# A change to a kernel

A Trainium2 kernel in Tile. Each change is traced through the code before it is run; then its result is given, and at the end why.

## The inputs

From the reference program:

~~~python
D_MODEL = 1024
BATCH = 1
SEQ = 2048
DEPTH = 1
CONV_WIDTH = D_MODEL
CONV_K = 3
N_Q_HEADS = 16
N_KV_HEADS = 4
HEAD_DIM = 64
ATTN_WIDTH = N_Q_HEADS * HEAD_DIM
KV_WIDTH = N_KV_HEADS * HEAD_DIM
WINDOW = 128
BLOCK = 128
N_BRANCHES = 2
EPS = 1e-6
NEG_INF = -1e30
IN_SIZES = (CONV_WIDTH, CONV_WIDTH, CONV_WIDTH, CONV_WIDTH,
            ATTN_WIDTH, KV_WIDTH, KV_WIDTH, ATTN_WIDTH,
            N_BRANCHES * D_MODEL)
IN_COLS = sum(IN_SIZES)
SPLIT_POINTS = tuple(int(c) for c in np.cumsum(IN_SIZES)[:-1])
kernel_name = "hybrid_shortconv_swa_sink_gated_block"
_drawn_inputs = setup_inputs
def setup_inputs(seed: int = 0) -> dict:
    key = jax.random.key(seed)
    ks = jax.random.split(key, 12)
    f32 = jnp.float32
    x = jax.random.normal(ks[0], (BATCH, SEQ, D_MODEL), f32)
    norm_g = 1.0 + 0.05 * jax.random.normal(ks[1], (DEPTH, D_MODEL), f32)
    w_in = jax.random.normal(ks[2], (DEPTH, D_MODEL, IN_COLS), f32) * D_MODEL ** -0.5
    conv_w = jax.random.normal(ks[3], (DEPTH, CONV_K, CONV_WIDTH), f32) * CONV_K ** -0.5
    q_norm_g = 1.0 + 0.05 * jax.random.normal(ks[4], (DEPTH, HEAD_DIM), f32)
    k_norm_g = 1.0 + 0.05 * jax.random.normal(ks[5], (DEPTH, HEAD_DIM), f32)
    sinks = 0.5 * jax.random.normal(ks[6], (DEPTH, N_Q_HEADS), f32)
    w_conv_out = jax.random.normal(ks[7], (DEPTH, CONV_WIDTH, D_MODEL), f32) * CONV_WIDTH ** -0.5
    w_attn_out = jax.random.normal(ks[8], (DEPTH, ATTN_WIDTH, D_MODEL), f32) * ATTN_WIDTH ** -0.5
    gate_b = 0.02 * jax.random.normal(ks[9], (DEPTH, N_BRANCHES * D_MODEL), f32)
    w_out = jax.random.normal(ks[10], (DEPTH, D_MODEL, D_MODEL), f32) * D_MODEL ** -0.5
    return {"x": x, "norm_g": norm_g, "w_in": w_in, "conv_w": conv_w,
            "q_norm_g": q_norm_g, "k_norm_g": k_norm_g, "sinks": sinks,
            "w_conv_out": w_conv_out, "w_attn_out": w_attn_out,
            "gate_b": gate_b, "w_out": w_out}
def setup_inputs(seed=0):
    import zlib
    import numpy as np
    out = dict(_drawn_inputs(seed))
    spreads = {}
    factors = {'q_norm_g': 8.0, 'k_norm_g': 8.0, 'sinks': 200.0, 'gate_b': 8.0}
    for name, (base, spread) in spreads.items():
        noise = np.random.default_rng([zlib.crc32(name.encode()), seed]).standard_normal(out[name].shape)
        drawn = base * np.exp(spread * noise) if base else spread * noise
        out[name] = __import__('jax').numpy.asarray(drawn.astype(out[name].dtype))
    for name, factor in factors.items():
        out[name] = (out[name] * factor).astype(out[name].dtype)
    return out
~~~

## The kernel

This version passes the check below. Parts that the changes do not touch are left out, as marked.

~~~python
from contextlib import ExitStack
import concourse.bass as bass
import concourse.tile as tile
from concourse import mybir
from concourse.masks import make_identity
from concourse._compat import with_exitstack
F32 = mybir.dt.float32
F32R = mybir.dt.float32r
I32 = mybir.dt.int32
AF = mybir.ActivationFunctionType
ALU = mybir.AluOpType
AX = mybir.AxisListType
P = 128
D = 1024
KC = D // P
T = 1024
H = 512
HB = H // P
NB = T // P
NH = 16
NKV = 4
G = NH // NKV
HD = 64
UC = 256
KP = KC // 2
# ... lines 26 to 32 left out
KV_BIG, W_FROM = 2, 10
W_LOADS = 0
KV_ORDER = 0
N_TAP, N_B = 3 * KC, 2 * KC
C_B, C_Q, C_K = N_TAP, N_TAP + N_B, N_TAP + N_B + 1
C_G = C_K + 1
C_S = C_G + KC
NC = C_S + NKV * 4
COL_V, COL_B, COL_C, COL_Z = 0, 1024, 2048, 3072
COL_Q, COL_K, COL_VV, COL_ZA = 4096, 5120, 5376, 5632
COL_GA, COL_GB = 6656, 7680
LH, UH = slice(0, HD), slice(HD, P)
QUADS = [slice(32 * k, 32 * k + 32) for k in range(4)]
# ... lines 46 to 51 stand in the diff
def block_kernel(
    ctx: ExitStack,
    tc: tile.TileContext,
    x: bass.AP,
# ... lines 56 to 72 stand in the diff
    rawpool = ctx.enter_context(tc.tile_pool(name="rawpool", bufs=2))
    big = ctx.enter_context(tc.tile_pool(name="big", bufs=19))
    upool = ctx.enter_context(tc.tile_pool(name="upool", bufs=2))
    small = ctx.enter_context(tc.tile_pool(name="small", bufs=12))
    ps_x = ctx.enter_context(tc.tile_pool(name="ps_x", bufs=2, space=bass.MemoryType.PSUM))
    ps_y = ctx.enter_context(tc.tile_pool(name="ps_y", bufs=1, space=bass.MemoryType.PSUM))
    ps_s = ctx.enter_context(tc.tile_pool(name="ps_s", bufs=1, space=bass.MemoryType.PSUM))
    ps_m = ctx.enter_context(tc.tile_pool(name="ps_m", bufs=3, space=bass.MemoryType.PSUM))
    dram = ctx.enter_context(tc.tile_pool(name="dram", bufs=1, space=bass.MemoryType.DRAM))
    def slot(shape, dt, name):
        return big.tile(shape, dt, tag="big", name=name)
    def optile(name, shape=(P, 2, H), dt=F32R):
        return oppool.tile(list(shape), dt, tag="op", name=name)
    def bank(name):
        return ps_x.tile([P, H], F32, tag="x", name=name)
    def mbank(name):
        return ps_m.tile([P, HB, P], F32, tag="m", name=name)
    ET = mybir.EngineType
    ctx.enter_context(tc.manual_schedule(
        engines={ET.PE, ET.Activation, ET.DVE, ET.Pool, ET.SP}))
    q2d = [[dram.tile([P, 2 * NB, 2, 2, HD], F32, name=f"q2d{t}_{j}") for j in range(NKV)]
           for t in range(NT)]
    kd = [dram.tile([NKV, P, 2, T], F32, name=f"kd{t}") for t in range(NT)]
    vd = dram.tile([NKV, HD, S // HD + 2, P], F32, name="vd")
# ... lines 97 to 102 stand in the diff
        return slice(q * H, (q + 1) * H)
    cols = consts.tile([P, NC], F32, name="cols")
    nc.scalar.dma_start(cols, consts_in)
    zero = slot([P, H], F32R, "zero")
    zf = zero.bitcast(F32)
    nc.vector.memset(zf, 0.0)
    seen = small.tile([P, 1], F32, tag="sx", bufs=4, name="seen")
# ... lines 110 to 112 left out
    ones = slot([P, P], F32, "ones")
    nc.gpsimd.memset(ones, 1.0)
    mask_f = slot([P, 2, HD], F32, "mask_f")
# ... lines 116 to 125 left out
    nsink_r = consts.tile([P, NKV, 2, 2], F32, name="nsink_r")
    gqk = consts.tile([P, 1], F32, name="gqk")
    hbias = consts.tile([P, 2 * KC], F32, name="hbias")
    def zero_prev():
        for j in range(NKV):
            nc.gpsimd.dma_start(vd[j, :, 0:2].rearrange("k n d -> k (n d)"), zf[LH, 0 : 2 * P])
# ... lines 132 to 139 left out
    def tap(i, c):
        return cols[:, i * KC + c : i * KC + c + 1]
    halo = consts.tile([P, KC, 2], F32, name="halo")
    class Woven:
# ... lines 144 to 150 left out
        def chain(self, *steps):
            left = list(steps)
            def step():
                left.pop(0)()
            self.steps.extend([step] * len(steps))
# ... lines 156 to 170 left out
    def rsqrt(a, n, name, src, scale, then):
# ... lines 172 to 174 left out
        steps = [
            lambda: ts(out=a, in0=src, scalar1=scale, scalar2=EPS, op0=ALU.mult, op1=ALU.add),
            lambda: ts(out=t.bitcast(I32), in0=a.bitcast(I32), scalar1=1, scalar2=None,
                       op0=ALU.logical_shift_right),
            lambda: ts(out=r.bitcast(I32), in0=t.bitcast(I32), scalar1=-1, scalar2=RSQRT_MAGIC,
                       op0=ALU.mult, op1=ALU.add)]
        for _ in range(3):
            steps += [
                lambda: nc.vector.tensor_tensor(out=t, in0=r, in1=r, op=ALU.mult),
                lambda: stt(out=t, in0=t, scalar=-0.5, in1=a, op0=ALU.mult, op1=ALU.mult),
                lambda: stt(out=r, in0=t, scalar=1.5, in1=r, op0=ALU.add, op1=ALU.mult)]
        return vec.chain(*steps, lambda: then(r))
    def split(hi, lo, src):
        nc.scalar.copy(hi, src)
        return vec.tensor_tensor(out=lo, in0=src, in1=hi.bitcast(F32), op=ALU.subtract)
    def add(o, a, b, eng=None):
        return (eng or vec).tensor_tensor(out=o, in0=a, in1=b, op=ALU.add)
    def sub(o, a, b, eng=None):
        return (eng or vec).tensor_tensor(out=o, in0=a, in1=b, op=ALU.subtract)
    def mul(o, a, b, eng=None):
        return (eng or vec).tensor_tensor(out=o, in0=a, in1=b, op=ALU.mult)
    plan, raws, ready, used, todo = [], {}, [], [0], []
    WRING, RAWS = 8, 4
# ... lines 198 to 214 stand in the diff
        n, h = divmod(i, 2)
        kind, srcs, key = plan[n]
        if n not in raw_of:
            raw_of[n] = rawpool.tile(
                [P, 2, 2, H], F32, tag="raw", name="w" + "_".join(str(i) for i in key) + "_raw")
        both = raw_of[n]
        if kind == "R":
            raw = both[:, h]
            for p in range(2):
                nc.sync.dma_start(raw[:, p], srcs[(2 * h + p) * P : (2 * h + p + 1) * P])
                for c in FIRST_X.get((i, p), ()):
# ... lines 226 to 234 stand in the diff
            w, c0 = srcs
            nc.sync.dma_start(raw, w[c0 // UC, h].rearrange("r (j c) -> r j c", c=UC))
        raws[i] = raw
        rawlive[0] += 1
    def ahead_loads():
        n = todo[0][0] if todo else len(ready)
        while len(raws) < min(2 * len(plan), 2 * n + 4) and rawlive[0] < RAWS:
            load_half()
    def wpair(name):
        return [wpool.tile([P, KP * UC], F32R, tag="w", name=f"{name}{i}") for i in "hl"]
    def pieces_of(n):
        kind, srcs, key = plan[n]
        name = "w" + "_".join(str(i) for i in key)
        w = {}
        def two(hi, lo, src):
            return (lambda: nc.scalar.copy(hi, src),
                    lambda: vec.tensor_tensor(
                        out=lo, in0=src, in1=hi.bitcast(F32), op=ALU.subtract))
        if kind == "R":
            return w, []
        if kind in "SP":
            def pair(h, m1, m2, nm):
                hi, lo = (v.rearrange("p (i j c) -> p i j c", i=2, c=P) for v in wpair(f"{name}_{nm}"))
                for i, m in enumerate((m1, m2)):
                    w[m] = (hi[:, i], lo[:, i])
                raw = raws[2 * n]
                return two(hi, lo, raw[:, h] if summed else raw[:, :, h])
            summed = []
            if kind == "P":
                return w, [(2, 2 * h, lambda h=h: pair(h, (h, 0), (h, 1), f"p{h}")) for h in range(2)]
            def single():
                hl = wpool.tile([P, 2, KP, P], F32R, tag="w", name=f"{name}_d")
                w[4] = (hl[:, 0], hl[:, 1])
                return two(hl[:, 0], hl[:, 1], raws[2 * n + 1][:, 1, 1])
# ... lines 269 to 276 stand in the diff
                return (lambda: None, f)
            def of_sums(*args):
                summed[0]()
                return pair(*args)
            return w, [(2, 0, lambda: pair(0, 1, 2, "a")), (1, 0, single), (0, 0, sums),
                       (2, 0, lambda: of_sums(0, 6, 5, "s")), (2, 2, lambda: of_sums(1, 3, 7, "t"))]
        def part(p):
            hi, lo = (v.rearrange("p (j c) -> p j c", c=UC) for v in wpair(f"{name}_{p}"))
            w[p] = (hi, lo)
            return two(hi, lo, raws[2 * n + p])
        return w, [(2, 0, lambda: part(0)), (2, 2, lambda: part(1))]
    def open_prep():
        n = len(ready)
        if n >= len(plan):
            return False
        w, pieces = pieces_of(n)
        ready.append(w)
        todo.extend((n, i) + p for i, p in enumerate(pieces))
        return True
    def piece():
# ... lines 297 to 299 left out
        need = [2 * n + i] if plan[n][0] in "TP" else [2 * n, 2 * n + 1][: 1 + min(i, 1)]
# ... lines 301 to 306 left out
    def force(n, m):
        while m not in ready[n]:
            ab = piece()
            assert ab is not None, (plan[n], m, live)
            for f in ab:
                f()
    def unit(key):
        n = used[0]
        assert plan[n][2] == key, (plan[n][2], key)
        while len(ready) <= n:
            open_prep()
        used[0] += 1
        return n
    Y = ps_y.tile([P, H], F32, tag="y", name="Y")
# ... lines 321 to 323 left out
    def product(ps, u, n, ops, start):
        force(u, n)
        hi, lo = ready[u][n]
        for j in range(KP):
            b = ops[n][j]
            for i, (w, m) in enumerate(((hi, 0), (hi, 1), (lo, 0))):
                nc.tensor.matmul(
                    ps, lhsT=w[:, j, :], rhs=b[:, m, :],
                    start=start and j == 0 and i == 0, stop=j == KP - 1 and i == 2,
# ... lines 333 to 338 left out
    def sunit(key, ops, fin, two=False):
        u = unit(key)
        nm = "_".join(str(i) for i in key)
        xb = bank(f"X{nm}")
        product(xb, u, 1, ops, True)
        nc.scalar.copy(Y, xb)
        yield
        if two:
            product(xb, u, 2, ops, False)
            fin(0, 0, xb)
            yield
        vb = bank(f"V{nm}")
        product(vb, u, 5, ops, True)
        s5 = spare(f"s5{nm}")
        nc.scalar.copy(s5, vb)
        yield
        product(Y, u, 6, ops, False)
        add(vb, s5, Y)
        yield
        if not two:
            product(xb, u, 2, ops, False)
            fin(0, 0, xb)
            yield
        product(Y, u, 7, ops, False)
        fin(1, 1, (Y, s5))
        yield
        product(vb, u, 3, ops, False)
        fin(0, 1, vb)
        yield
        product(Y, u, 4, ops, False)
        fin(1, 0, Y)
        yield
    def qunit(key, ops, fin):
        u = unit(key)
        nm = "_".join(str(i) for i in key)
        for q in range(2):
            for i in range(2):
                ps = bank(f"Q{nm}_{i}_{q}")
                for p in range(2):
                    force(u, (i, p))
                    hi, lo = ready[u][i, p]
                    for j in range(KP):
                        b = ops[B_AT[p, q]][j]
                        for k, (w, m) in enumerate(((hi, 0), (hi, 1), (lo, 0))):
                            nc.tensor.matmul(
                                ps, lhsT=w[:, j, :], rhs=b[:, m, :],
                                start=p == 0 and j == 0 and k == 0, stop=p == 1 and j == KP - 1 and k == 2)
                    if p:
                        fin(i, q, ps)
                        live[0] -= 2 * q
                    yield
    def kv_by_token(places, banks):
        for blocks, chunks, last in places:
            for c in chunks:
                hi, lo = ready[c // 4][c // 2 % 2]
# ... lines 394 to 418 left out
    def x_load(t, b, eng):
        xt = optile(f"x{t}_{b}", (P, D), F32)
# ... lines 421 to 423 left out
    def x_square(xt, ss, i, junk=None):
# ... lines 425 to 444 left out
    def op_split(t, m, j, src, ops):
        o = new_op(f"h{t}", m, j, ops)
        split(o[:, 0], o[:, 1], src)
# ... lines 448 to 452 left out
    def third(c, st):
        raw = st["raw"]
        sub(raw[c - 1, 1], raw[c, 1], raw[c - 1, 1])
    def norm_r(t, c, st):
        x_norm(st["raw"][c, 1], c, st["rb"][1])
    def first_sum(j, st):
        raw = st["raw"]
        sub(raw[2 * j, 0], raw[2 * j, 1], raw[2 * j, 0])
    def second_sum(j, st):
        raw = st["raw"]
        sub(raw[2 * j, 0], raw[2 * j + 1, 1], raw[2 * j, 0])
    def last_sum(j, st, to=None):
        raw = st["raw"]
        o = st.setdefault("t4", {})[j] = raw[2 * j, 0] if to is None else to
        sub(o, raw[2 * j + 1, 0], raw[2 * j, 0])
    def form(t, m, j, st):
        raw = st["raw"]
        src = {8: (0, 1), 1: (0, 0), 2: (1, 0), 3: (1, 1), 5: (0, 0), 6: (0, 0), 7: (0, 1)}.get(m)
        op_split(t, m, j, raw[2 * j + src[0], src[1]] if src else st["t4"][j], st["ops"])
    tick = [0]
    at = {}
    def put(n, f):
        at.setdefault(max(n, tick[0] + 1), []).append(f)
    def run(gen):
        while True:
            tick[0] += 1
            if next(gen, gen) is gen:
                tick[0] -= 1
                return
            ahead_loads()
            hi, lo = (piece() if tick[0] >= W_FROM else None) or (None, None)
            if hi:
                hi()
            fs = at.pop(tick[0], [])
            for f in fs[:3]:
                f()
            if lo:
                lo()
            for f in fs[3:]:
                f()
            vec.some(WOVEN)
# ... lines 494 to 499 left out
    class KV:
# ... lines 501 to 517 left out
        def values(self, n):
            rooted[n // 2]()
            for b in (2 * n, 2 * n + 1):
                v = slot([P, NKV, 2, HD], F32R, f"v0_{b}")
                src = self.banks[b][:, UC:].rearrange("p (j d) -> p j d", d=HD)
# ... lines 523 to 546 left out
    def k_out(t, i, q, pt):
        nm = f"k{t}_{i}_{q}"
        hi, lo = slot([P, H], F32R, f"{nm}_h"), slot([P, H], F32R, f"{nm}_l")
# ... lines 550 to 559 left out
    def head_reduce(sq, ss, n):
        vec.tensor_reduce(
            out=ss[:, n * 8 : (n + 1) * 8], in_=sq.rearrange("p (h d) -> p h d", d=HD), axis=AX.X, op=ALU.add)
# ... lines 563 to 566 left out
    def squares_sum(a, name):
        got = small.tile([P, 32], F32, tag="sm", name=f"{name}_g")
        both = small.tile([P, 32], F32, tag="sm", name=f"{name}_b")
        av = a.rearrange("p (m s) -> p s m", s=2)
        for k in range(4):
            nc.scalar.copy(got[QUADS[k]], av[QUADS[k ^ 1], k % 2])
        return both, [
            lambda k=k: nc.vector.tensor_tensor(
                out=both[QUADS[k]], in0=av[QUADS[k], k % 2], in1=got[QUADS[k]], op=ALU.add)
            for k in range(4)]
    def fin_q(t, j):
# ... lines 578 to 580 left out
        def fin(i, q, val):
            nm = f"q{t}_{j}_{i}_{q}"
            qt = slot([P, H], F32, f"{nm}_t")
            into(qt, val)
            wait = QWAIT if (t, j) == (0, 0) else 0
            if wait:
                put(tick[0] + wait, lambda: parts(i, q, qt))
            else:
                parts(i, q, qt)
            def sums():
                if by_pe:
                    pt = turn4(qt, f"pt{nm}")
                else:
                    pt = mbank(f"pt{nm}")
                    vec.transpose(out=pt.rearrange("p b q -> p (b q)"), in_=qt)
                sq = head_square(pt, nm)
                put(tick[0] + 1, lambda: reduce(sq))
            def reduce(sq):
                if by_pe:
                    head_reduce(sq, ss, 2 * i + q)
                else:
                    n = 2 * i + q
                    vec.tensor_reduce(
                        out=ss[:, n * 16 : (n + 1) * 16], in_=sq.rearrange("p (h d) -> p h d", d=32),
                        axis=AX.X, op=ALU.add)
                left[0] -= 1
                if left[0] == 0:
                    put(tick[0] + 1, rms)
            put(tick[0] + 1 + (wait if by_pe else TURN_WAIT), sums)
        def parts(i, q, qt):
            nm = f"q{t}_{j}_{i}_{q}"
            hi, lo = slot([P, H], F32R, f"{nm}_h"), slot([P, H], F32R, f"{nm}_l")
            nc.scalar.activation(out=hi, in_=qt, func=AF.Copy, scale=gqk)
# ... lines 614 to 621 stand in the diff
            if by_pe:
                head_rms(ss, f"q{t}_{j}", by_query)
            else:
                both, adds = squares_sum(ss, f"q{t}_{j}")
                vec.chain(*adds)
                head_rms(both, f"q{t}_{j}", by_query)
        def by_query(r):
# ... lines 629 to 638 left out
        return fin
    def fin_k(t):
        ss = small.tile([P, 32], F32, tag="ss", bufs=3, name=f"kss{t}")
        nats = {}
        def fin(i, q, val):
            nm = f"k{t}_{i}_{q}"
            kt = slot([P, H], F32, f"{nm}_t")
            into(kt, val)
            def sums():
                pt = turn4(kt, f"pt{nm}")
                nat = slot([P, H], F32, f"{nm}_n")
                nc.scalar.copy(nat, pt.rearrange("p b q -> p (b q)"))
                sq = head_square(pt, nm)
                put(tick[0] + 1, lambda: reduce(nat, sq))
            def reduce(nat, sq):
                nats[i, q] = nat
                head_reduce(sq, ss, 2 * i + q)
                if len(nats) == 4:
                    put(tick[0] + 1, rms)
            put(tick[0] + 1, sums)
        def rms():
            head_rms(ss, f"k{t}", scaled)
        def scaled(r):
            for n, (i, q) in enumerate(nats):
# ... lines 663 to 665 left out
                put(tick[0] + 3 + 2 * n, lambda i=i, q=q: back(i, q))
        def back(i, q):
            k_out(t, i, q, turn4(nats[i, q], f"pbk{t}_{i}_{q}"))
        return fin
    def fin_v(t):
        def fin(i, q, val):
            nm = f"v{t}_{i}_{q}"
            vt = slot([P, H], F32, f"{nm}_t")
            into(vt, val)
            def turn():
                pt = turn4(vt, f"pt{nm}")
                hb = (t * NB + q * HB + 1) * 2
                for e in range(2):
                    v = slot([P, HB, 2, HD], F32R, f"{nm}_{e}")
                    split(v[:, :, 0], v[:, :, 1], pt[:, :, HALVES[e]])
                    for n, half in enumerate(HALVES):
                        to = vd[2 * i + e, :, hb : hb + 2 * HB].rearrange(
# ... lines 683 to 690 left out
    def att_load(t, j, b):
        nm = f"{t}_{j}_{b}"
        gb = t * NB + b
# ... lines 694 to 706 left out
        for kt, k0, to, n in blocks:
# ... lines 708 to 712 left out
    def att_load_v(t, j, b):
# ... lines 714 to 716 left out
        src = vd[j, :, hb : hb + 4].rearrange("k n d -> k (n d)")
        nc.sync.dma_start(v4[UH], src)
        pairs = src[:, 0 : 2 * P].unsqueeze(1).to_broadcast([HD, 2, 2 * P])
        (rows, _, cols_) = pairs.ap
# ... lines 721 to 747 left out
        st = small.tile([P, 6, G], F32, tag="st", name=f"st{nm}")
# ... lines 749 to 756 left out
        sg, st, rv = got
# ... lines 758 to 765 left out
        p, st = got
# ... lines 767 to 777 left out
    def att_back(t, j, b, fd):
        x = slot([P, G, P], F32, f"x{t}_{j}_{b}")
        src = fd.rearrange("(a r) (b x) -> b r a x", a=4, b=4)
# ... lines 781 to 832 left out
    def fin_cv(t, k, ys):
# ... lines 834 to 836 left out
        def fin(i, q, val):
# ... lines 838 to 865 left out
    def fin_b(t, j, ys):
        def fin(i, q, val):
# ... lines 868 to 873 left out
    def fin_g(t, w, j):
        def fin(i, q, val):
            k = 2 * j + i
            th = slot([P, H], F32, f"th{t}_{w}_{k}_{q}")
# ... lines 878 to 887 left out
    def fin_z(t, j, src, nm, use):
        other = {}
        def load():
            for i, q in ((0, 0), (1, 1), (0, 1), (1, 0)):
                o = slot([P, H], F32, f"{nm}in{t}_{j}_{i}_{q}")
                nc.sync.dma_start(o, src[2 * j + i, :, hs(q)])
                other[i, q] = o
        def fin(i, q, val):
# ... lines 896 to 909 left out
        return fin, load
    def split_op(src, name):
        o = optile(name)
        split(o[:, 0], o[:, 1], src)
        return o
    YA_CHUNKS = (0, 2, 4, 6, 1, 3, 5, 7)
    def mm_t(ps, u, half, opt, q, last):
        cs = slice(half * P, (half + 1) * P)
        for n, k in enumerate(YA_CHUNKS):
            j, p = divmod(k, 2)
            force(u, p)
            hi, lo = ready[u][p]
            o = opt[k, q]
            for i, (w, m) in enumerate(((hi, 0), (hi, 1), (lo, 0))):
                nc.tensor.matmul(
                    ps, lhsT=w[:, j, cs], rhs=o[:, m, :],
                    start=n == 0 and i == 0, stop=n == KC - 1 and i == 2)
            if n == KP - 1:
# ... lines 928 to 930 left out
    def quarters(order):
        return [(hf, q) for q in order for hf in range(2)]
    def branch(t, key, j, opt, fin, order):
        u = unit((key, t, j))
        for n, (hf, q) in enumerate(quarters(order)):
            ps = bank(f"{key}{t}_{j}_{hf}_{q}")
            yield from mm_t(ps, u, hf, opt, q, n == 3)
            fin(2 * j + hf, q, ps)
            yield
    def load(src, k, q, name):
        tl = slot([P, H], F32, name)
        nc.sync.dma_start(tl, src[k, :, hs(q)])
        return tl
    def yb_first(t, ops, fin):
        u = unit(("yb", t, 0))
        order = [[(i, q, n, k) for n, k in enumerate((0, 2, 4, 1, 3, 5, 6, 7))]
                 for q in (1, 0) for i in range(2)]
        order = order[0][:6] + order[1][:6] + order[0][6:] + order[1][6:] + order[2] + order[3]
        banks = {}
        for s, (i, q, n, k) in enumerate(order):
            if n == 0:
                banks[i, q] = (mbank(f"yb{t}_{i}_{q}").rearrange("p b q -> p (b q)") if i
                               else bank(f"yb{t}_{i}_{q}"))
            j, p = divmod(k, 2)
            force(u, (i, p))
            hi, lo = ready[u][i, p]
            b = ops[B_AT[p, q]][j]
            for m, (w, l) in enumerate(((hi, 0), (hi, 1), (lo, 0))):
                nc.tensor.matmul(
                    banks[i, q], lhsT=w[:, j, :], rhs=b[:, l, :],
                    start=n == 0 and m == 0, stop=n == KC - 1 and m == 2,
                    skip_group_check=True)
            if n == KC - 1:
                fin(i, q, banks[i, q])
# ... lines 965 to 978 stand in the diff
                y, s5 = val
                add(s5, y, s5)
# ... lines 981 to 988 stand in the diff
            pair = upool.tile([P, 2 * H + 2], F32, tag="u", name=f"tha{t}_{j}_{n}")
            for i, (hf, q) in enumerate(quarters(order)[2 * n : 2 * n + 2]):
                k = 2 * j + hf
                th[k, q] = pair[:, hs(i)]
                nc.sync.dma_start(th[k, q], gd[t][0][k, :, hs(q)])
        def fin(k, q, ps):
            m = th[k, q]
            vec.scalar_tensor_tensor(
                out=m, in0=m, scalar=1.0, in1=ps, op0=ALU.add, op1=ALU.mult)
            nc.gpsimd.dma_start(mt[t][k, :, hs(q)], m, accum_op=ALU.add)
        return branch(t, "ya", j, opt, fin, order), get
    def fin_o(n):
# ... lines 1001 to 1008 stand in the diff
            xr = xrs[i, q]
            vec.scalar_tensor_tensor(
# ... lines 1011 to 1073 stand in the diff
    st = x_state(0)
    raw, ops, xs = st["raw"], st["ops"], st["x"]
    xts, plain_ops = {}, {}
    FIRST_X = {(0, 0): (1,), (0, 1): (2, 3), (1, 0): (4,), (1, 1): (5,), (2, 0): (6,), (2, 1): (7,)}
    def xt_load(c, q):
        if c not in xts:
            xts[c] = optile(f"xt{c}", (P, T), F32)
        h = raw[c, q] = xts[c][:, hs(q)]
        nc.sync.dma_start(h, xt2[c * P : (c + 1) * P, hs(q)])
# ... lines 1083 to 1085 left out
    for _ in range(WARM):
# ... lines 1087 to 1096 left out
    for n in range(KC // 2):
        u, h = divmod(n, 2)
        if n < KP - KV_BIG:
            live[0] += 2
            w = [[v[:, p * H : (p + 1) * H] for p in range(2)] for v in wpair(f"wkv{n}")]
        else:
            w = [[slot([P, H], F32R, f"wkv{n}_{p}{i}") for p in range(2)] for i in "hl"]
# ... lines 1104 to 1119 left out
    for c in range(KC):
# ... lines 1121 to 1240 left out
    def attention(t, places):
        for r, n in enumerate(places):
            j, b = divmod(r, NB)
            got = {}
            def step(k, f, got=got):
# ... lines 1246 to 1260 left out
    def next_tile(t, n0):
        st = x_state(t)
        raw, ops, xs = st["raw"], st["ops"], st["x"]
        def ld(b):
            xs[b] = x_load(t, b, nc.scalar)
# ... lines 1266 to 1289 left out
        for c in range(KC):
            put(n0 + 6 + c // 2, lambda c=c: raw_load(t, 0, c, st))
            put(n0 + 11 + c // 2, lambda c=c: norm_l(t, c, st))
            put(n0 + (13 if c % 2 == 0 else 18) + c // 2, lambda c=c: raw_load(t, 1, c, st))
        for j in range(KP):
            put(n0 + 16 + j, lambda j=j: form(t, 1, j, st))
            put(n0 + 18 + j, lambda j=j: norm_r(t, 2 * j, st))
            put(n0 + 19 + j, lambda j=j: first_sum(j, st))
            put(n0 + 20 + j, lambda j=j: form(t, 5, j, st))
            put(n0 + 22 + j, lambda j=j: norm_r(t, 2 * j + 1, st))
            put(n0 + 23 + j, lambda j=j: third(2 * j + 1, st))
            put(n0 + 23 + j, lambda j=j: second_sum(j, st))
            put(n0 + 25 + j, lambda j=j: form(t, 6, j, st))
            put(n0 + 28 + j, lambda j=j: form(t, 2, j, st))
            put(n0 + 30 + j, lambda j=j: form(t, 7, j, st))
            put(n0 + 25 + j, lambda j=j: last_sum(j, st))
            put(n0 + 32 + j // 2, lambda j=j: form(t, 3, j, st))
            put(n0 + 34 + j // 2, lambda j=j: form(t, 4, j, st))
    tick0 = 0
    for t in range(NT):
        ops = state[t]["ops"]
        ys, yc, opa = {}, {}, {}
        att = {"raw": {}, "ops": {}}
# ... lines 1313 to 1322 left out
        if t > 0:
            run(sunit(("k", t), ops, fin_k(t)))
            run(sunit(("v", t), ops, fin_v(t)))
        firsts = [(("ga", t, j), fin_g(t, 0, j)) for j in range(EARLY[t])]
        firsts += [(("q", t, j), fin_q(t, j)) for j in range(NKV)]
        for n, (key, fin) in enumerate(firsts):
            run((qunit if t == n == 0 else sunit)(key, ops, fin))
        for k in range(KC):
            run(sunit(("cv", t, k), ops, fin_cv(t, k, ys)))
            if k % 2:
                run(sunit(("b", t, k // 2), ops, fin_b(t, k // 2, ys)))
        for w, key in enumerate(("ga", "gb")):
            for j in range(0 if w else EARLY[t], NJ):
                run(sunit((key, t, j), ops, fin_g(t, w, j)))
        def use_o(k, q, o):
            nc.sync.dma_start(ocd[t][k, :, hs(q)], o)
        def ca(m, j):
            form(f"c{t}", m, j, att)
        def use_y(k, q, y):
            att["raw"][k, q] = y
            if k >= KC - 2:
                ca(B_AT[k % 2, q], k // 2)
# ... lines 1345 to 1351 stand in the diff
                a0 = tick[0]
                for i, (m, j) in enumerate([(m, j) for m in (8, 1, 3, 2) for j in range(KP - 1)]):
                    put(a0 + (1, 1, 2, 2, 3, 3, 3, 3, 4, 6, 6, 7)[i], lambda m=m, j=j: ca(m, j))
                for j in range(KP):
                    put(a0 + (3, 6, 9, 9)[j], lambda j=j: first_sum(j, att))
                    put(a0 + (10, 11, 16, 13)[j], lambda j=j: third(2 * j + 1, att))
                    put(a0 + (10, 10, 11, 13)[j], lambda j=j: ca(5, j))
                    put(a0 + (10, 12, 12, 15)[j], lambda j=j: second_sum(j, att))
                    put(a0 + (11, 15, 16, 16)[j], lambda j=j: ca(6, j))
                    put(a0 + (16, 16, 17, 18)[j], lambda j=j: last_sum(j, att))
                    put(a0 + (15, 17, 18, 18)[j], lambda j=j: ca(7, j))
                    put(a0 + (19, 18, 20, 18)[j], lambda j=j: ca(4, j))
# ... lines 1364 to 1395 stand in the diff
    def by_chunk(a):
        return a.reshape(-1, P).T
    def twice(a):
        return np.concatenate([a.reshape(HD, 1)] * 2)
    def branch(a):
        return a.reshape(KP, 2, P, -1, UC).transpose(3, 1, 2, 0, 4).reshape(-1, 2, P, KP * UC)
# ... lines 1402 to 1412 stand in the diff
    from concourse.bass_utils import run_bass_kernel_spmd as _run
    nc = _bacc.Bacc(
        "TRN2", target_bir_lowering=False, num_devices=1, dynamic_dma_scratch_size=4096)
    arrays, args = {}, []
    for name, a in _layout(_np, **{k: _np.asarray(v) for k, v in inputs.items()}).items():
        a = _np.ascontiguousarray(a)
        arrays[f"in_{name}"] = a
        args.append(nc.dram_tensor(f"in_{name}", a.shape, mybir.dt.from_np(a.dtype), kind="ExternalInput").ap())
    args.append(nc.dram_tensor("out_0", arrays["in_x"].shape, F32, kind="ExternalOutput").ap())
# ... lines 1422 to 1425 left out
~~~

## The check

Each version is built for the chip and then run in the instruction-level simulator with its race detector on. The run must end, and the outputs must be finite and agree with the reference within bounds. A version can fail by a data race, a semaphore race, a deadlock, NaN or inf, wrong values, a read of memory that it has not written, or a refusal by the build. The simulator fills memory that was never written with NaN and refuses most reads of bytes that still belong to an earlier tile. Tile gives a tile its slot at its first write; tiles of one tag take their slots in the order in which the code first writes them, while other ready work may be reordered; a deadlock over slots is found when the kernel is built.

## Change 1, to the kernel above

~~~diff
--- before.py
+++ after.py
@@ -46,6 +46,22 @@
 PE_TURNS = ((0, 0), (0, 1))
 TURN_WAIT = 3
 EARLY = (1, 0)
+CSUM_AT = (5, 8, 11, 14)
+CONV_AT = (2, 2, 3, 3, 4, 4, 5, 5, 6, 6, 7, 7, 8, 8, 9, 9, 10, 10, 11, 11, 12, 12, 13, 13, 15, 15, 16, 16, 18, 18, 19, 19)
+WO_AT = (29, 29, 30, 30, 31, 31, 32, 32)
+WO_FORM_AT = (2, 2, 3, 3, 4, 4, 5, 5, 6, 6, 7, 7, 5, 6, 7, 8, 8, 8, 9, 9, 10, 10, 11, 11, 11, 11, 12, 12,
+              13, 13, 14, 14, 13, 14, 15, 15, 16, 16, 17, 17, 15, 16, 16, 17, 18, 18, 19, 19)
+DMA_SUMS = ("cv", "b", "ga", "gb", "z")
+VECTOR_SUMS = (("cv", 0, 0), ("cv", 1, 0), ("ga", 0, 0))
+COLS_OF = {
+    "k": (COL_K, UC, P), "v": (COL_VV, UC, P), "q": (COL_Q, UC, P), "cv": (COL_C, P, COL_V - COL_C),
+    "b": (COL_B, UC, P), "ga": (COL_GA, UC, P), "gb": (COL_GB, UC, P), "z": (COL_Z, UC, P),
+    "za": (COL_ZA, UC, P), "yb": (0, UC, P), "ya": (0, UC, P)}
+UNITS = [(w, j) for w, n in (
+    ("k", 1), ("v", 1), ("q", NKV), ("cv", KC), ("b", KC // 2), ("ga", KC // 2), ("gb", KC // 2),
+    ("z", KC // 2), ("za", KC // 2), ("yb", KC // 2), ("ya", KC // 2)) for j in range(n)]
+def unit_index(key):
+    return UNITS.index((key[0], key[2] if len(key) > 2 else 0))
 V_, F_, B_, X_, L_, O_, S_ = 4, 2, 4, 9, 10, 13, 15
 HALVES = (LH, UH)
 @with_exitstack
@@ -56,17 +72,16 @@
     xt: bass.AP,
     consts_in: bass.AP,
     wkv: bass.AP,
-    w_in: bass.AP,
+    w_units: bass.AP,
     w_conv_out: bass.AP,
-    w_attn_out: bass.AP,
     w_out: bass.AP,
     out: bass.AP,
 ):
     nc = tc.nc
     S = x.shape[1]
     NT = S // T
-    x2, out2, xt2, w_in2 = x[0], out[0], xt, w_in
-    w_co, w_ao, w_o = w_conv_out, w_attn_out, w_out[0]
+    x2, out2, xt2 = x[0], out[0], xt
+    w_co, w_o = w_conv_out, w_out[0]
     consts = ctx.enter_context(tc.tile_pool(name="consts", bufs=1))
     oppool = ctx.enter_context(tc.tile_pool(name="oppool", bufs=28))
     wpool = ctx.enter_context(tc.tile_pool(name="wpool", bufs=8))
@@ -97,6 +112,7 @@
     od = [dram.tile([KC, P, T], F32, name=f"od{t}") for t in range(NT)]
     ocd = [dram.tile([KC, P, T], F32, name=f"ocd{t}") for t in range(NT)]
     yd = [dram.tile([KC, P, T], F32, name=f"yd{t}") for t in range(NT)]
+    csd = [dram.tile([4, KP, P, H], F32, name=f"csd{t}") for t in range(NT)]
     mt = [dram.tile([KC, P, T], F32, name=f"mt{t}") for t in range(NT)]
     gd = [[dram.tile([KC, P, T], F32, name=f"gd{t}_{i}") for i in range(2)] for t in range(NT)]
     def hs(q):
@@ -198,17 +214,23 @@
     ADDED = 2
     live, rawlive = [0], [0]
     raw_of, summed_in = {}, set()
+    def by_dma(key):
+        return key[0] in DMA_SUMS and key not in VECTOR_SUMS
     def block_of(n, h, k):
         kind, srcs, key = plan[n]
         w, c0 = srcs[h]
         if key[0] == "o":
             return w[:, :, c0 : c0 + P].rearrange("(j p) r c -> r p j c", p=2)[:, k]
-        return w[c0 // P].rearrange("r (p j c) -> r p j c", p=2, c=P)[:, k]
+        return w_units[unit_index(key)].rearrange("r (k h j c) -> r k h j c", k=2, h=2, c=P)[:, k, h]
     def added(n):
         if n not in summed_in:
             summed_in.add(n)
             raw = raws[2 * n + 1]
-            nc.gpsimd.dma_start(raw[:, 0, 1], block_of(n, 1, 1), accum_op=ALU.add)
+            if by_dma(plan[n][2]):
+                nc.gpsimd.dma_start(raw[:, 0, 1], block_of(n, 1, 1), accum_op=ALU.add)
+            else:
+                return (lambda: add(raw[:, 0, 1], raw[:, 0, 1], raw[:, 1, 1]),)
+        return ()
     def load_half(i=None):
         if i is None:
             i = next(k for k in range(2 * len(plan)) if k not in raws)
@@ -226,9 +248,12 @@
                     xt_load(c, 0)
         elif kind in "SP":
             raw = both.rearrange("p k h (j c) -> p k h j c", c=P)
-            for k in range(2) if key[0] == "o" else (slice(0, 2),):
-                nc.sync.dma_start(raw[:, k, h], block_of(n, h, k))
-            if kind == "S" and h:
+            if key[0] == "o":
+                for k in range(2):
+                    nc.sync.dma_start(raw[:, k, h], block_of(n, h, k))
+            elif not h:
+                nc.sync.dma_start(both.rearrange("p k h x -> p (k h x)"), w_units[unit_index(key)])
+            if kind == "S" and h and by_dma(key):
                 put(tick[0] + ADDED, lambda: added(n))
         else:
             raw = both[:, h].rearrange("p k (j c) -> p (k j) c", c=UC)
@@ -269,8 +294,8 @@
             def sums():
                 raw = raws[2 * n]
                 def f():
-                    added(n)
                     summed.append(vec.chain(
+                        *added(n),
                         lambda: sub(raw[:, 0, 0], raw[:, 0, 1], raw[:, 0, 0]),
                         lambda: sub(raw[:, 1, 1], raw[:, 1, 1], raw[:, 0, 0]),
                         lambda: sub(raw[:, 1, 0], raw[:, 1, 0], raw[:, 0, 0])))
@@ -614,8 +639,8 @@
             vec.scalar_tensor_tensor(
                 out=lo, in0=qt, scalar=gqk, in1=hi.bitcast(F32), op0=ALU.mult, op1=ALU.subtract)
             for e in range(2):
-                for half, src, eng in ((LH, hi, nc.gpsimd), (UH, lo, nc.sync)):
-                    eng.dma_start(
+                for half, src in ((LH, hi), (UH, lo)):
+                    nc.gpsimd.dma_start(
                         q2d[t][j][half, q * 2 * HB : (q + 1) * 2 * HB, i, e, :],
                         src[HALVES[e]].bitcast(F32).rearrange("p (b x) -> p b x", x=HD))
         def rms():
@@ -965,14 +990,17 @@
                 live[0] -= 2 * (1 - q)
             if s % KP == KP - 1:
                 yield
-    def yb_unit(t, j, ops):
+    def y_unit(t, w, j, ops):
         th = {}
-        order = ((0, 1), (1, 1), (0, 0), (1, 0)) if j == 0 else ((0, 0), (1, 1), (0, 1), (1, 0))
+        order = ((0, 0), (1, 1), (0, 1), (1, 0))
+        if j == 0:
+            order = ((0, 1), (1, 1), (0, 0), (1, 0)) if w else ((0, 0), (1, 0), (0, 1), (1, 1))
+        key = ("yb" if w else "ya", t, j)
         def get(n):
-            pair = upool.tile([P, 2 * H + 2], F32, tag="u", name=f"thb{t}_{j}_{n}")
+            pair = upool.tile([P, 2 * H + 2], F32, tag="u", name=f"th{w}{t}_{j}_{n}")
             for e, (i, q) in enumerate(order[2 * n : 2 * n + 2]):
                 th[i, q] = pair[:, hs(e)]
-                nc.sync.dma_start(th[i, q], gd[t][1][2 * j + i, :, hs(q)])
+                nc.sync.dma_start(th[i, q], gd[t][w][2 * j + i, :, hs(q)])
         def fin(i, q, val):
             m = th[i, q]
             if isinstance(val, tuple):
@@ -981,8 +1009,14 @@
                 val = s5
             vec.scalar_tensor_tensor(
                 out=m, in0=m, scalar=1.0, in1=val, op0=ALU.add, op1=ALU.mult)
-            nc.sync.dma_start(mt[t][2 * j + i, :, hs(q)], m)
-        return yb_first(t, ops, fin) if j == 0 else sunit(("yb", t, j), ops, fin), get
+            to = mt[t][2 * j + i, :, hs(q)]
+            if w:
+                nc.sync.dma_start(to, m)
+            else:
+                nc.gpsimd.dma_start(to, m, accum_op=ALU.add)
+        if j:
+            return sunit(key, ops, fin), get
+        return (yb_first(t, ops, fin) if w else qunit(key, ops, fin)), get
     def ya_unit(t, j, opt, order):
         th = {}
         def get(n):
@@ -1001,8 +1035,16 @@
         xrs = {}
         def rows_of(i):
             return slice((2 * n + i) * P, (2 * n + i + 1) * P)
+        two = {}
         def get(i, q):
-            xr = xrs[i, q] = slot([P, H], F32, f"xr{n}_{i}_{q}")
+            if n < 2:
+                k = q if n == 0 else int((i, q) in ((0, 1), (1, 0)))
+                if k not in two:
+                    two[k] = upool.tile([P, 2 * H + 2], F32, tag="u", name=f"xr{n}_{k}")
+                xr = two[k][:, hs(i)]
+            else:
+                xr = slot([P, H], F32, f"xr{n}_{i}_{q}")
+            xrs[i, q] = xr
             nc.sync.dma_start(xr, x2[rows_of(i), hs(q)])
         def fin(i, q, val):
             o = plain(val, f"o{n}_{i}_{q}")
@@ -1011,63 +1053,62 @@
                 out=xr, in0=o, scalar=0.5, in1=xr, op0=ALU.mult, op1=ALU.add)
             nc.sync.dma_start(out2[rows_of(i), hs(q)], xr)
         return fin, get
-    def wo_side(n0, st):
-        raw = st["raw"]
-        def ld(c):
+    def wo_side(n0, n1, st):
+        def ld(c, q):
+            h = st["raw"][c, q] = slot([P, H], F32, f"wo_{c}_{q}")
+            nc.sync.dma_start(h, w_o[c * P : (c + 1) * P, hs(q)])
+        for c in range(KC):
             for q in range(2):
-                h = raw[c, q] = slot([P, H], F32, f"wo_{c}_{q}")
-                nc.scalar.dma_start(h, w_o[c * P : (c + 1) * P, hs(q)])
-        def sums(j):
-            a, b = 2 * j, 2 * j + 1
-            sub(raw[a, 1], raw[b, 1], raw[a, 1])
-            sub(raw[a, 0], raw[b, 1], raw[a, 0])
-        for j in range(KP):
-            for i in range(2):
-                put(n0 + 2 * j + i, lambda c=2 * j + i: ld(c))
-            put(n0 + 6 + 2 * j, lambda j=j: form(2, 1, j, st))
-            put(n0 + 7 + 2 * j, lambda j=j: sub(raw[2 * j, 0], raw[2 * j, 1], raw[2 * j, 0]))
-            put(n0 + 8 + 2 * j, lambda j=j: form(2, 5, j, st))
-            put(n0 + 9 + 2 * j, lambda j=j: sums(j))
-            put(n0 + 17 + j, lambda j=j: form(2, 6, j, st))
-            put(n0 + 28 + j, lambda j=j: form(2, 2, j, st))
-            put(n0 + 30 + j, lambda j=j: form(2, 7, j, st))
-            put(n0 + 22 + j, lambda j=j: last_sum(j, st))
-            put(n0 + 32 + j // 2, lambda j=j: form(2, 3, j, st))
-            put(n0 + 34 + j // 2, lambda j=j: form(2, 4, j, st))
+                put(n0 + WO_AT[c], lambda c=c, q=q: ld(c, q))
+        got = iter(WO_FORM_AT)
+        for m in (1, 2, 8, first_sum, 3, 5, second_sum, 6, lambda j, st: third(2 * j + 1, st), 7, last_sum, 4):
+            for j in range(KP):
+                n = n1 + next(got)
+                if callable(m):
+                    put(n, lambda j=j, m=m: m(j, st))
+                else:
+                    put(n, lambda j=j, m=m: form("wo", m, j, st))
     NJ = KC // 2
     for t in range(NT):
         def s(key, *srcs):
             plan.append(("S", srcs, key))
-        def at_(key, c0):
-            s(key, (w_in2, c0), (w_in2, c0 + P))
+        def at_(key):
+            s(key, (None, 0), (None, P))
         if t == 0:
             for i in range(2):
                 plan.append(("R", wkv[i * H : (i + 1) * H], ("kv", i)))
         else:
-            at_(("k", t), COL_K)
-            at_(("v", t), COL_VV)
+            at_(("k", t))
+            at_(("v", t))
         for j in range(EARLY[t]):
-            at_(("ga", t, j), COL_GA + j * UC)
+            at_(("ga", t, j))
         for j in range(NKV):
-            at_(("q", t, j), COL_Q + j * UC)
+            at_(("q", t, j))
         if t == 0:
             plan[2] = ("P",) + plan[2][1:]
         for k in range(KC):
-            s(("cv", t, k), (w_in2, COL_C + k * P), (w_in2, COL_V + k * P))
+            at_(("cv", t, k))
             if k % 2:
-                at_(("b", t, k // 2), COL_B + (k // 2) * UC)
-        for key, c0 in (("ga", COL_GA), ("gb", COL_GB), ("z", COL_Z), ("za", COL_ZA)):
+                at_(("b", t, k // 2))
+        for key in ("ga", "gb", "z", "za"):
             for j in range(EARLY[t] if key == "ga" else 0, NJ):
-                at_((key, t, j), c0 + j * UC)
+                at_((key, t, j))
         for j in range(NJ):
-            s(("yb", t, j), (w_ao, j * UC), (w_ao, j * UC + P))
+            at_(("yb", t, j))
             if j == 0:
                 plan[-1] = ("P",) + plan[-1][1:]
         for j in range(NJ):
-            plan.append(("T", (w_co, j * UC), ("ya", t, j)))
+            if t + 1 < NT:
+                plan.append(("T", (w_co, j * UC), ("ya", t, j)))
+            else:
+                at_(("ya", t, j))
+                if j == 0:
+                    plan[-1] = ("P",) + plan[-1][1:]
     for n in range(S // P // 2):
         t, c0 = divmod(2 * n * P, T)
         s(("o", n), (mt[t], c0), (mt[t], c0 + P))
+        if n == 0:
+            plan[-1] = ("P",) + plan[-1][1:]
     state = {}
     def x_state(t):
         return state.setdefault(t, {"raw": {}, "ops": {}, "x": {}, "ss": {}})
@@ -1345,7 +1386,25 @@
         zs = [("z", j) + fin_z(t, j, yd[t], "z", use_o) for j in range(NJ)]
         zs += [("za", j) + fin_z(t, j, od[t], "za", use_y) for j in range(NJ)]
         zs[0][3]()
+        def csum(n, j):
+            raw, to = {}, csd[t]
+            def ld():
+                for i in range(2):
+                    for q in range(2):
+                        o = raw[i, q] = slot([P, H], F32, f"cr{t}_{j}_{i}_{q}")
+                        nc.sync.dma_start(o, ocd[t][2 * j + i, :, hs(q)])
+            def out(m, a, b, c):
+                sub(a, b, c)
+                nc.sync.dma_start(to[m, j], a)
+            put(n, ld)
+            put(n + 2, lambda: out(0, raw[0, 0], raw[0, 1], raw[0, 0]))
+            put(n + 3, lambda: out(1, raw[0, 1], raw[1, 1], raw[0, 1]))
+            put(n + 4, lambda: out(2, raw[1, 1], raw[1, 1], raw[0, 0]))
+            put(n + 5, lambda: out(3, raw[1, 0], raw[1, 0], raw[1, 1]))
         for n, (key, j, fin, _) in enumerate(zs):
+            if n == NJ - 1 and t + 1 == NT:
+                for i in range(NJ):
+                    csum(tick[0] + CSUM_AT[i], i)
             if n + 1 < len(zs):
                 put(tick[0] + 4, zs[n + 1][3])
             else:
@@ -1364,32 +1423,47 @@
             run(sunit((key, t, j), ops, fin))
         n0 = tick[0]
         n1 = n0 + KC + 7 * (NJ - 2)
-        for n, (k, q) in enumerate((k, q) for q in range(2) for k in YA_CHUNKS):
-            def oc_load(k=k, q=q):
-                yc[k, q] = load(ocd[t], k, q, f"ocr{t}_{k}_{q}")
-            def oc_form(k=k, q=q):
-                opa[k, q] = split_op(yc[k, q], f"opa{t}_{k}_{q}")
-            put(n1 - 11 + n, oc_load)
-            put(n1 + 2 + n // 2, oc_form)
-        rest = [yb_unit(t, j, att["ops"]) for j in range(NJ)]
-        rest += [ya_unit(t, j, opa, (0, 1)) for j in range(NJ)]
+        conv = {"raw": {}, "ops": {}}
+        def conv_op(n, m, j):
+            src = {8: (0, 1), 1: (0, 0), 2: (1, 0), 3: (1, 1)}.get(m)
+            got = slot([P, H], F32, f"oc{t}_{m}_{j}")
+            if src:
+                nc.sync.dma_start(got, ocd[t][2 * j + src[0], :, hs(src[1])])
+            else:
+                nc.sync.dma_start(got, csd[t][(5, 7, 6, 4).index(m), j])
+            put(n, lambda: op_split(f"y{t}", m, j, got, conv["ops"]))
+        if t + 1 < NT:
+            for n, (k, q) in enumerate((k, q) for q in range(2) for k in YA_CHUNKS):
+                def oc_load(k=k, q=q):
+                    yc[k, q] = load(ocd[t], k, q, f"ocr{t}_{k}_{q}")
+                def oc_form(k=k, q=q):
+                    opa[k, q] = split_op(yc[k, q], f"opa{t}_{k}_{q}")
+                put(n1 - 11 + n, oc_load)
+                put(n1 + 2 + n // 2, oc_form)
+        else:
+            for i, (m, j) in enumerate((m, j) for m in (1, 2, 8, 3, 5, 6, 7, 4) for j in range(KP)):
+                n = n1 + CONV_AT[i]
+                put(n - 3, lambda n=n, m=m, j=j: conv_op(n, m, j))
+            wo_side(n0 + 13, n0 + 2 * KC + 7 * (2 * NJ - 3), x_state(NT))
+        rest = [y_unit(t, 1, j, att["ops"]) for j in range(NJ)]
+        if t + 1 < NT:
+            rest += [ya_unit(t, j, opa, (0, 1)) for j in range(NJ)]
+        else:
+            rest += [y_unit(t, 0, j, conv["ops"]) for j in range(NJ)]
         rest[0][1](0)
         for n, (gen, get) in enumerate(rest):
-            put(tick[0] + (1 if 0 < n < NJ else 1), lambda get=get: get(1))
+            put(tick[0] + 1, lambda get=get: get(1))
             if n + 1 < len(rest):
-                put(tick[0] + (7 if n < NJ else 5), lambda n=n: rest[n + 1][1](0))
-            if n == NJ:
-                if t + 1 < NT:
-                    next_tile(t + 1, tick[0] + 1)
-                else:
-                    wo_side(tick[0] + 1, x_state(NT))
+                put(tick[0] + (7 if n < NJ or t + 1 == NT and n > NJ else 5), lambda n=n: rest[n + 1][1](0))
+            if n == NJ and t + 1 < NT:
+                next_tile(t + 1, tick[0] + 1)
             run(gen)
         tick0 = tick[0]
     fins = [fin_o(n) for n in range(S // P // 2)]
     for n, (fin, get) in enumerate(fins):
-        for i, iq in enumerate(((0, 0), (1, 1), (0, 1), (1, 0))):
+        for i, iq in enumerate(((0, 0), (1, 1), (0, 1), (1, 0)) if n else ((0, 0), (1, 0), (0, 1), (1, 1))):
             put(tick[0] + 1 + i, lambda iq=iq, get=get: get(*iq))
-        run(sunit(("o", n), state[NT]["ops"], fin))
+        run((sunit if n else qunit)(("o", n), state[NT]["ops"], fin))
     assert not at, sorted(at)
 def _layout(np, x, norm_g, w_in, conv_w, q_norm_g, k_norm_g, sinks, w_conv_out, w_attn_out, gate_b,
             w_out):
@@ -1402,11 +1476,15 @@
     s = sinks.reshape(NKV, 1, 2, 2).transpose(3, 0, 1, 2)
     s = np.broadcast_to(s[:, None], (2, HD, NKV, 2, 2)).reshape(P, NKV * 4)
     cols = [by_chunk(conv_w), by_chunk(gate_b), twice(q_norm_g), twice(k_norm_g), by_chunk(norm_g), s]
-    def units(a):
-        return a.reshape(KP, 2, P, -1, P).transpose(3, 2, 1, 0, 4).reshape(-1, P, KC * P)
+    def unit(w, j):
+        c0, step, to = COLS_OF[w]
+        a = {"yb": w_attn_out, "ya": w_conv_out}.get(w, w_in)
+        a = a.reshape(KP, 2, P, -1)
+        ab = [a[..., c0 + j * step + h * to :][..., :P] for h in range(2)]
+        return np.stack(ab).transpose(3, 2, 0, 1, 4).reshape(P, 2 * KC * P)
     return {"x": x, "xt": x[0].T, "consts": np.concatenate(cols, axis=1),
             "wkv": w_in[0, :, COL_K:COL_ZA],
-            "w_in": units(w_in), "w_conv_out": branch(w_conv_out), "w_attn_out": units(w_attn_out), "w_out": w_out}
+            "w_units": np.stack([unit(w, j) for w, j in UNITS]), "w_conv_out": branch(w_conv_out), "w_out": w_out}
 def kernel(**inputs):
     import numpy as _np
     import concourse.bacc as _bacc
~~~

### Trace

1. Hunks, in order.
 - Constants: `CSUM_AT`, `CONV_AT` (32 entries), `WO_AT` (8), `WO_FORM_AT` (48), `COLS_OF`, `UNITS`.
 - Arguments: `w_in` and `w_attn_out` become one DRAM input `w_units`.
 - New DRAM tiles `csd`.
 - `block_of`, `added`, `load_half`: one load per S/P unit packed in `w_units` into the raw tile. Some weight sums move to Vector.
 - `q2d` stores of `lo`: from the sync queue to gpsimd.
 - `y_unit` serves yb and the last tile's ya. `fin_o` takes `u` slots for n < 2.
 - `wo_side` gets a new schedule. Plan kinds change for last-tile ya and o0.
 - `csum` and `conv_op` are added. o0 runs by `qunit`. `_layout` packs `w_units`.

2. Weight packing. `a.reshape(KP, 2, P, -1)` has axes j,k,r,col. The stack adds h in front: h,j,k,r,c. `transpose(3, 2, 0, 1, 4)` gives r,k,h,j,c, that is 2·2·4·128 = 2048 columns. The raw tile `[P, 2, 2, H]` has 2·2·512 = 2048 and is read as `"p k h (j c)"`, so the orders agree. For cv, h=1 starts at 2048 + 128k − 2048 = 128k, which is COL_V. `unit_index` takes `key[2]`, or 0 for `("k", t)`. The indexing is consistent.

3. Is h=1 readable when its own load is gone? `elif not h:` loads the whole tile at the even half. `load_half` takes the smallest missing index, so the even half comes first. The odd half then issues no load of its own and records `raws[i] = raw`. The "o" units still load `raw[:, k, h]` for both k and h. Every byte has a writer first.

4. Sums. `added` either accumulates `block_of(n, 1, 1)` by DMA into `raw[:, 0, 1]` or returns an add of `raw[:, 1, 1]`, the same block. The add heads the vector chain, before `sub(raw[:, 1, 1], ...)` overwrites its source. A second call returns `()` because `summed_in` holds n; for Vector units the put at `ADDED` is guarded by `by_dma(key)`, so the lambda cannot be lost.

5. `csum` against the in-place sums. `first_sum`: r00 = r01−r00, and `out(0, ...)` is the same (m=5). `third`: r01 = r11−r01, and `out(1, ...)` is the same (m=7). `second_sum`: r11−r00, as `out(2, ...)` into r11, after out 1 has read r11 (m=6). `last_sum`: r10 minus that, as out 3 (m=4). `(5,7,6,4).index(m)` maps 0,1,2,3 accordingly. The values match.

6. Is `ocd` stored before `csum` loads it? Let b be the tick before z3. The loads come at b+5, 8, 11, 14 for j=0..3. z3 takes 7 ticks, so j=3's stores precede b+14 unless the omitted part of `fin_z` delays them by about seven ticks. The `csd` stores end at b+19. `conv_op` reads `csd` at n1+10−3 = n0+29, with n0 = b+35. Both are tile DRAM, so the ordering comes from tracked accesses. The omitted `fin_z` lines leave a small doubt.

7. Conv operands, with n1 = n0+8+14 = n0+22. yb0 runs ticks n0+1..8, yb1..3 end at n0+29, ya0 covers 30..37, ya1 38..44, ya2 45..51, ya3 52..58. Forms: m=1 at 24–25, m=2 at 26–27, m=8 at 28–29, m=3 at 30–31, m=5 at 32–33, m=6 at 34–35, m=7 at 37–38, m=4 at 40–41. ya0 by `qunit` needs m=1 at 30, m=2 at 31, q=1's operands from 34. ya1 needs m=5 at 39, 6 at 40, 7 at 42, 4 at 44. Each is formed earlier.

8. Do the 28 "op" slots suffice? Seven operand kinds by four is 28; m=8 serves only the P unit. In yb3 (ticks 23..29) the products go 1,5,6,2,7,3,4, releasing four slots each. Conv m=1 at 24 takes those of product 1 (tick 23), m=2 at 26 those of 5 (24), m=8 at 28 those of 6 (25), m=3 at 30 those of 2 (26), m=5 at 32 those of 7, m=6 those of 3, m=7 at 37 those of 4 (29). m=4 at 40 takes ya0's m=8 slots, finished at 36. No writer waits on a later reader.

9. The same pattern for w_out. `n0 + 2*KC + 7*(2*NJ-3)` = n0+51. wo m=1 is at 53 after ya3's product 1 at 52; m=2 at 55, m=8 at 57, m=3 at 59, m=5 at 61, m=6 at 64, m=7 at 67, m=4 at 69. o0 runs 59..66, so m=8 frees by 66. o1 needs m=5 at 68, m=7 at 71, m=4 at 73. In-place order: first sums at 5..8 come after m=1 at 2..3; second sums 11,11,12,12 after m=5 at 10,10,11,11; thirds from 13 after m=8 at 6–7; last sums 15,16,16,17 after m=6 at 13–14. All hold, j by j.

10. "big", 19 slots. wo loads take 16 at ticks 42–45. The last conv input is loaded at 38 and split at 41. That leaves three for other uses. o0 and o1 residuals use "u"; o2's slots come at 75, after wo's last form at 70. Around z/za: at b+18 there are about 4+4 att raws, za2's 4 and csum(3)'s 4, so 16, plus temporaries. csum(2) ends at b+16. Attention's own slots at that time stand in omitted lines, so this is the tightest count and cannot be completed.

11. "u", 2 slots. `sunit` finishes (0,0) at tick 4 and (1,1) at 5, and the next pair is fetched at +7. In ya0 by `qunit`, (0,0) and (1,0) finish at 2 and 4, and ya1's first pair is fetched at +5. Its order `((0, 0), (1, 0), (0, 1), (1, 1))` matches the issue order. In o0, k = q gives tiles {(0,0),(1,0)} and {(0,1),(1,1)}; in o1, {(0,0),(1,1)} and {(0,1),(1,0)}. The halves `hs(i)` are distinct and gets precede fins.

12. Accumulate order on `mt`. yb stores by `nc.sync.dma_start(to, m)`, and ya adds by gpsimd with `accum_op`. The Trainium skill's DMA page warns that an accumulate beside another access to the same bytes loses data unless it waits on the earlier semaphore. Both name one tile region, so the dependency supplies that wait. o4 loads `mt[1]` long after ya3.

13. `qunit` for ya0 and o0 asks for keys `(i, p)`; the P pieces write `(h, 0)`, `(h, 1)`. Both plan entries are turned to "P" after their append, o0 under `if n == 0`. The `lo` stores to `q2d` change queue only: DRAM and SBUF operands stay legal.

14. Weighing. No certain fault was found. The riskiest new accesses are the `csum` tiles in "big" and the reads of `csd`; the latter close with `nc.sync.dma_start(to[m, j], a)` issued well before `conv_op`. What remains is a possible deadlock over "big" slots while attention ends, which the printed lines do not show. The forecast is a pass.

Verdict before the run: it passes the check (chance of passing: 77 in 100).

### Result

The version passed the check.

## Why change 1 passed

A near version deadlocked:

~~~text
DeadlockException: Deadlock detected!
Tile cr1_0_1_0_15566 (needed by I-15567, InstDMACopy from kernel.py::1395) is waiting for a slot of tag 'big' of pool 'big' (bufs=19); all of that tag's slots are held by cr1_0_0_0_15562, cr1_0_0_1_15564, zain1_0_0_0_14984, zain1_0_0_1_14988, zain1_0_1_0_14990, zain1_0_1_1_14986, zain1_1_0_0_15120, zain1_1_0_1_15124, zain1_1_1_0_15126, zain1_1_1_1_15122, zain1_2_0_0_15252, zain1_2_0_1_15256, zain1_2_1_0_15258, zain1_2_1_1_15254, zain1_3_0_0_15384, zain1_3_0_1_15388, zain1_3_1_0_15390, zain1_3_1_1_15386, zas1_7_1_15558.
If the tiles on a line above must be live at the same time, raise bufs= for their tag or give some of them another tag.
[cut]
~~~

From that version to this one:

~~~diff
--- before.py
+++ after.py
@@ -1403,5 +1403,5 @@
             put(n + 5, lambda: out(3, raw[1, 0], raw[1, 0], raw[1, 1]))
         for n, (key, j, fin, _) in enumerate(zs):
-            if n == len(zs) - 1 and t + 1 == NT:
+            if n == NJ - 1 and t + 1 == NT:
                 for i in range(NJ):
                     csum(tick[0] + CSUM_AT[i], i)
~~~

The place most exposed is the 19-slot tag "big". `csum` takes four of its tiles per call, and the attention results held for the later sums come from the same tag. What keeps the schedule workable is `if n == NJ - 1 and t + 1 == NT:`, which queues the four `csum` calls as z3 begins.

Call that tick b. `CSUM_AT` puts the loads at b+5, 8, 11 and 14, and each call's last store five ticks later. The za inputs come at b+4, 11, 18 and 25, so at b+18 twelve of them meet, of the `csum` tiles, only `csum(3)`'s four. By b+25, when za3's inputs make sixteen, every `csum` store has been issued.

The near version tested `n == len(zs) - 1`, so `csum` started with za3. Its message shows sixteen `zain1_...` tiles, `zas1_7_1`, `cr1_0_0_0` and `cr1_0_0_1`: 19 slots. The third load of `csum(0)`, `cr1_0_1_0`, finds none. The printed sums and forms that use up the att inputs run on to a0+20, while `csum(0)` already loads at a0+5. The slot rule and the holders come from the message, the ticks from the code. The build stops there, so the near version has no program. The passing simulator run settles nothing about the chip.

The trace in hindsight. The forecast was right. Step 10 decided it: it named "big" as the tightest count and got 16 at b+18 correctly, but left the sum open for omitted attention lines. It did not say that moving `csum` later would meet all sixteen att inputs. Step 10 is false in "o2's slots come at 75": o1 ends at 73 and the first get is put at 74, still after the last wo form at 70. Step 14 ranked the `csd` reads beside this, which the near run does not support as the tight place. Steps 6 and 10 rested on omitted lines. The pass settles the doubt over "big" for the build, and step 6's doubt over late `ocd` stores only as far as the check sees.

To carry over. When a change adds temporaries to a shared slot tag, count every tile of that tag live at the tick where they are loaded; work queued a few units later can meet long-held inputs and find no free slot.
